# A change to a kernel

A Trainium2 kernel in raw Bass. Each change is traced through the code before it is run; then its result is given, and at the end why.

## The inputs

From the reference program:

~~~python
D_MODEL = 1024
BATCH = 1
SEQ = 256
DEPTH = 2
HG_HEADS = 4
HG_W = D_MODEL // 4
HG_DK = HG_W // HG_HEADS
ML_HEADS = 4
ML_W = D_MODEL // 4
ML_DH = ML_W // ML_HEADS
FX_HEADS = 8
FX_W = D_MODEL // 2
FX_DH = FX_W // FX_HEADS
D_MIX = HG_W + ML_W + FX_W
SPLIT_SIZES = (HG_W, HG_W, HG_W, HG_W, ML_W, ML_W, ML_W, ML_HEADS, ML_HEADS, ML_W, FX_W, FX_W, FX_W, FX_HEADS)
D_IN = 4 * HG_W + 4 * ML_W + 2 * ML_HEADS + 3 * FX_W + FX_HEADS
CONV_K = 4
CHUNK = 64
Q_BLOCK = 128
D_FF = ((8 * D_MODEL // 3 + 127) // 128) * 128
N_EXPERTS = 8
TOP_K = 2
D_FF_EXPERT = 7 * D_MODEL // 2
EXPERT_BLOCK = 256
N_DENSE = (DEPTH + 1) // 2
N_MOE = DEPTH // 2
EPS = 1e-6
kernel_name = "hymba_style_hgrn2_mlstm_fox_moe"
_drawn_inputs = setup_inputs
def setup_inputs(seed: int = 0) -> dict:
    key = jax.random.key(seed)
    ks = jax.random.split(key, 24)
    f32 = jnp.float32
    def nrm(k, shape, scale):
        return jax.random.normal(k, shape, f32) * scale
    return {
        "x": nrm(ks[0], (BATCH, SEQ, D_MODEL), 1.0),
        "attn_norm": 1.0 + nrm(ks[1], (DEPTH, D_MODEL), 0.02),
        "w_in": nrm(ks[2], (DEPTH, D_MODEL, D_IN), D_MODEL ** -0.5),
        "hgrn_lb": nrm(ks[3], (DEPTH, HG_W), 0.5),
        "hgrn_norm": 1.0 + nrm(ks[4], (DEPTH, HG_W), 0.02),
        "mlstm_conv": nrm(ks[5], (DEPTH, CONV_K, 2 * ML_W), CONV_K ** -0.5),
        "mlstm_b_i": nrm(ks[6], (DEPTH, ML_HEADS), 0.1),
        "mlstm_b_f": jnp.linspace(3.0, 6.0, ML_HEADS, dtype=f32)[None, :] + nrm(ks[7], (DEPTH, ML_HEADS), 0.1),
        "mlstm_norm": 1.0 + nrm(ks[8], (DEPTH, ML_W), 0.02),
        "fox_b_f": jnp.linspace(1.0, 6.0, FX_HEADS, dtype=f32)[None, :] + nrm(ks[9], (DEPTH, FX_HEADS), 0.1),
        "w_out": nrm(ks[10], (DEPTH, D_MIX, D_MODEL), D_MIX ** -0.5),
        "ffn_norm": 1.0 + nrm(ks[11], (DEPTH, D_MODEL), 0.02),
        "dense_w_gate": nrm(ks[12], (N_DENSE, D_MODEL, D_FF), D_MODEL ** -0.5),
        "dense_w_up": nrm(ks[13], (N_DENSE, D_MODEL, D_FF), D_MODEL ** -0.5),
        "dense_w_down": nrm(ks[14], (N_DENSE, D_FF, D_MODEL), D_FF ** -0.5),
        "router": nrm(ks[15], (N_MOE, D_MODEL, N_EXPERTS), D_MODEL ** -0.5),
        "moe_w_gate": nrm(ks[16], (N_MOE, N_EXPERTS, D_MODEL, D_FF_EXPERT), D_MODEL ** -0.5),
        "moe_w_up": nrm(ks[17], (N_MOE, N_EXPERTS, D_MODEL, D_FF_EXPERT), D_MODEL ** -0.5),
        "moe_w_down": nrm(ks[18], (N_MOE, N_EXPERTS, D_FF_EXPERT, D_MODEL), D_FF_EXPERT ** -0.5),
        "final_norm": 1.0 + nrm(ks[19], (D_MODEL,), 0.02),
    }
def setup_inputs(seed=0):
    import zlib
    import numpy as np
    out = dict(_drawn_inputs(seed))
    spreads = {}
    factors = {'hgrn_norm': 7.991,
     'mlstm_b_i': 64.0,
     'mlstm_norm': 4.786,
     'final_norm': 22.561,
     'ffn_norm': 2.864}
    for name, (base, spread) in spreads.items():
        noise = np.random.default_rng([zlib.crc32(name.encode()), seed]).standard_normal(out[name].shape)
        drawn = base * np.exp(spread * noise) if base else spread * noise
        out[name] = __import__('jax').numpy.asarray(drawn.astype(out[name].dtype))
    for name, factor in factors.items():
        out[name] = (out[name] * factor).astype(out[name].dtype)
    return out
~~~

## The kernel

This version passes the check below. Parts that the changes do not touch are left out, as marked.

~~~python
from contextlib import ExitStack
import concourse.bass as bass
# ... lines 3 to 8 stand in the diff
AX = mybir.AxisListType
EPS = 1e-6
BIG = 1e30
BANK = 512
def kernel_body(nc, x, attn_norm, w_in, hgrn_lb, hgrn_norm, mlstm_conv, mlstm_b_i,
# ... lines 14 to 16 left out
    _, SEQ, D = x.shape
    DEPTH = w_in.shape[0]
    T = SEQ // P
    KD = D // P
    HW = hgrn_norm.shape[1]
    FW = D - 2 * HW
    DH = 64
    NH = HW // DH
# ... lines 25 to 27 left out
    NE = router.shape[2]
# ... lines 29 to 38 left out
    SLABS = [[(HF0, HW), (HQ0, HW)], [(MQ0, 2 * HW)], [(FQ0, FW)], [(FK0, FW)], [(FV0, FW)],
             [(MV0, HW), (MO0, HW)], [(HI0, 2 * HW)]]
    FEATURE_MAJOR = [True, True, True, True, False, False, False]
    NHALF = 2 * len(SLABS)
    STEPS = NHALF - 2
# ... lines 44 to 60 stand in the diff
            return ctx.enter_context(nc.sbuf_tensor(name, shape, dt))
        def sem(name):
            return ctx.enter_context(nc.semaphore(name))
        ps = [ctx.enter_context(nc.psum_tensor(f"bank{i}", [P, BANK], F32)) for i in range(8)]
# ... lines 65 to 72 stand in the diff
        PT = last_slot[:, 3072:4096]
        OM = last_slot[:, 0:1024].rearrange("p (t h d) -> p t h d", t=T, h=2 * NH)
        SQ = last_slot[:, 1024:2048].rearrange("p (t h d) -> p t h d", t=T, h=2 * NH)
# ... lines 76 to 98 stand in the diff
        MM = sb("MM", [P, 2 * P])
        LM = sb("LM", [P, 8, P])
        SEL = sb("SEL", [NH, NH, P])
        mhalf = sb("mhalf", [P, 2 * NH])
        PR = sb("PR", [68, P])
        PC = sb("PC", [P, 68])
# ... lines 105 to 108 left out
        LB = sb("LB", [P, 5, 2])
# ... lines 110 to 120 left out
        PCa = PC[:, 0:16].rearrange("p (l c) -> p l c", l=DEPTH)
        PCf = PC[:, 16:32].rearrange("p (l c) -> p l c", l=DEPTH)
        PCc = PC[:, 32:64].rearrange("p (l j c) -> p l j c", l=DEPTH, j=CK)
# ... lines 124 to 149 stand in the diff
        s_prT = sem("param_rows_turned")
        s_pc = sem("param_cols_ready")
        s_lb = sem("lower_bound_steps")
# ... lines 153 to 157 left out
        s_xt = sem("normalised_turned")
        s_hT = sem("hT_ready")
        s_res = sem("residual_added")
# ... lines 161 to 189 left out
        s_S = sem("attn_scores")
# ... lines 191 to 222 left out
        s_lg = sem("router_logits")
        s_rt = sem("routing_steps")
        s_rx = sem("routing_exp")
        s_rk = sem("routing_ranks")
# ... lines 227 to 243 stand in the diff
        s_gi = sem("mlstm_g_turned")
        s_fr = sem("residual_final")
# ... lines 246 to 251 stand in the diff
        RT_DIFF = RT_CHOSEN + 1
        block = ctx.enter_context(nc.Block())
        @block.sync
        def _(sp):
            sp.dma_start(X[:, :, :], x[0].rearrange("(t p) d -> p t d", p=P)).then_inc(s_x, 16)
            sp.dma_start(PR[0:16, :], attn_norm.rearrange("l (c p) -> (l c) p", p=P)).then_inc(s_par, 16)
            sp.dma_start(PR[16:32, :], ffn_norm.rearrange("l (c p) -> (l c) p", p=P)).then_inc(s_par, 16)
            sp.dma_start(PR[32:64, :], mlstm_conv.rearrange("l j (c p) -> (l j c) p", p=P)).then_inc(s_par, 16)
            sp.dma_start(PR[64:68, :], hgrn_lb.rearrange("l (c p) -> (l c) p", p=P)).then_inc(s_par, 16)
            for l in range(DEPTH):
                for src, c0, n in ((mlstm_b_i, 0, NH), (mlstm_b_f, NH, NH), (fox_b_f, 2 * NH, NFH)):
                    sp.dma_start(GB[:, l, c0:c0 + n], src[l:l + 1, :].to_broadcast([P, n])).then_inc(s_par, 16)
                wi = w_in[l].rearrange("(k p) n -> p k n", p=P)
                sp.dma_start(WG[:, l, :, 0:2 * NH], wi[:, :, MI0:MI0 + 2 * NH]).then_inc(s_par, 16)
                sp.dma_start(WG[:, l, :, 2 * NH:16], wi[:, :, FF0:FF0 + NFH]).then_inc(s_par, 16)
            def slot(s, k, n):
                return ring[:, s * SLOT:s * SLOT + k * n].rearrange("p (k n) -> p k n", k=k)
            released = {}
            def claim(u):
                if u - RING in released:
                    sp.wait_ge(*released[u - RING])
                return u % RING
            def columns(u, w, pieces):
                s, at = claim(u), 0
# ... lines 276 to 281 left out
            def rows(u, w, r0, n):
                s = claim(u)
                sp.dma_start(slot(s, n // P, D), w[r0:r0 + n, :].rearrange("(j p) n -> p j n", p=P))\
                    .then_inc(w_loaded[s], LOADED)
            for l in range(DEPTH):
                u = unit_base[l]
                for i, pieces in enumerate(SLABS):
                    columns(u + i, w_in[l], pieces)
                    released[u + i] = (s_pp, NHALF * l + 2 * i + 2)
                    if l == 0 and i == 0:
                        for ll in range(DEPTH):
                            sp.dma_start(HNG[:, ll, 0:HW], hgrn_norm[ll:ll + 1, :].to_broadcast([P, HW])).then_inc(s_par, 16)
                            sp.dma_start(HNG[:, ll, HW:], mlstm_norm[ll:ll + 1, :].to_broadcast([P, HW])).then_inc(s_par, 16)
                        sp.dma_start(RW[:, :, :], router[0].rearrange("(k p) e -> p k e", p=P)).then_inc(s_par, 16)
# ... lines 296 to 300 left out
                if l == 0:
                    for c0, n in DCH:
                        columns(u, dense_w_gate[0], [(c0, n)])
                        columns(u + 1, dense_w_up[0], [(c0, n)])
                        rows(u + 2, dense_w_down[0], c0, n)
                        blocks = (c0 + n) // P
# ... lines 307 to 337 stand in the diff
            sp.wait_ge(s_lg, 1)
            sp.dma_start(fgain, final_norm.rearrange("(a d) -> a d", a=1).to_broadcast([P, D])).then_inc(s_fg, 16)
            for t in range(T):
                sp.wait_ge(s_fin, t + 1)
                sp.dma_start(out[0, t * P:(t + 1) * P, :], XN[:, t, :]).then_inc(s_out, 16)
            sp.wait_ge(s_out, 16 * T)
        @block.gpsimd
        def _(pool):
# ... lines 346 to 350 left out
            def select(ap, op, pattern, base, mult, fill):
                pool.wait_ge(s_cst, n[0])
                done(pool.affine_select(out=ap, in_=ap, compare_op=op, fill=fill, base=base,
                                        pattern=pattern, channel_multiplier=mult))
# ... lines 355 to 390 left out
            for l in range(DEPTH):
# ... lines 392 to 395 left out
                for k in range(1, LEVELS):
# ... lines 397 to 402 left out
                    pool.tensor_tensor(KDk[:, k % 2, :], HK[:, :], DX[:, k % 2, :], ALU.mult).then_inc(s_kd, 1)
                pool.wait_ge(s_gr, l + 1)
                pool.tensor_scalar(G2[:, :, NH:, :], G2[:, :, NH:, :], 0.5, 0.5, ALU.mult, ALU.add).then_inc(s_g2, 1)
                pool.wait_ge(s_g2, 2 * l + 1)
                g2 = G2[:, :, :, :].rearrange("p t h d -> p t (h d)")
                pool.tensor_tensor(g2, g2, HNG[:, l, :].unsqueeze(1).to_broadcast([P, T, 2 * HW]), ALU.mult).then_inc(s_g2, 1)
                for t in range(T):
                    pool.wait_ge(s_hs, T * l + t + 1)
                    pool.tensor_scalar(hs[:, 1, t, :], hs[:, 0, t, :], 1.0 / DH, EPS, ALU.mult, ALU.add).then_inc(s_hr0, 1)
# ... lines 412 to 417 stand in the diff
        def _(act):
            def square_sums(i):
                if i == 0:
                    act.wait_ge(s_x, 16)
# ... lines 422 to 429 stand in the diff
                b = ps[i % 2]
                two = b[:, :].rearrange("p (c t) -> p c t", c=2)
                t = i % 2
                if i == 0:
                    act.copy(FZ, b[:, :]).then_inc(s_pe, 1)
                elif i == 1:
                    act.copy(HQ[:, :], b[:, :]).then_inc(s_pe, 1)
                elif i in (2, 3):
                    act.wait_ge(s_pad, l + 1)
                    act.copy(MR[:, 2 * t:2 * t + 2, CK - 1:], two).then_inc(s_pe, 1)
                elif i in (4, 5):
                    act.mul(FQ[:, 2 * t:2 * t + 2, :], two, SCALE).then_inc(s_pe, 1)
                elif i in (6, 7):
                    act.copy(FK[:, 2 * t:2 * t + 2, :], two).then_inc(s_pe, 1)
                elif i in (8, 9):
                    act.copy(FV[:, t, :], b[:, :]).then_inc(s_pe, 1)
                elif i in (10, 11):
                    act.copy(VM[:, t, :, 0:DH], b[:, 0:HW].rearrange("p (h d) -> p h d", h=NH))
                    act.copy(G2[:, t, NH:, :], b[:, HW:].rearrange("p (h d) -> p h d", h=NH)).then_inc(s_pe, 1)
# ... lines 449 to 489 left out
            for l in range(DEPTH):
# ... lines 491 to 501 left out
                else:
                    for c in range(2):
                        ins = act.activation(HK[:, 256 * c:256 * c + 256], NK[:, 256 * c:256 * c + 256], ACT.Exp,
                                             scale=-1.0, bias=LB[:, 3, c:c + 1])
# ... lines 506 to 531 left out
                act.activation(G2[:, :, NH:, :], G2[:, :, NH:, :], ACT.Tanh, scale=0.5).then_inc(s_gr, 1)
                act.wait_ge(s_ho, l + 1)
                act.copy(OM[:, :, 0:NH, :], ps[0][:, :].rearrange("p (t h d) -> p t h d", t=T, h=NH)).then_inc(s_oc, 1)
# ... lines 535 to 543 left out
                act.copy(mixT[:, 0:4, 0:P], ps[3][:, :].rearrange("p (c t) -> p c t", c=4)).then_inc(s_me, 1)
                square_sums(2 * l + 1)
                if l == 0:
                    for i in range(DFF // P):
                        act.wait_ge(s_gu, i + 1)
# ... lines 549 to 575 stand in the diff
        def _(dve):
            def bc(ap, shape):
                return ap.to_broadcast(shape)
            def normalise(i):
                dve.wait_ge(s_rms, i + 1)
                for t in range(T):
                    dve.tensor_scalar(XN[:, t, :], X[:, t, :], st[:, i, 1, t:t + 1], None, ALU.mult).then_inc(s_xn, 1)
            def turned(i, gain):
                for b in range(4):
                    t, c = b // 2, 4 * (b % 2)
                    dve.wait_ge(s_xt, 4 * i + b + 1)
                    dve.tensor_tensor(hT[:, c:c + 4, t * P:(t + 1) * P], ps[b][:, :].rearrange("p (c t) -> p c t", c=4),
                                      bc(gain[:, c:c + 4].unsqueeze(2), [P, 4, P]), ALU.mult).then_inc(s_hT, 1)
            def add_residual(ready):
                for n in range(2):
                    for t in range(T):
                        ready(n, t)
                        xs = X[:, t, n * BANK:(n + 1) * BANK]
                        dve.tensor_tensor(xs, xs, ps[4 + 2 * n + t][:, :], ALU.add).then_inc(s_res, 1)
# ... lines 595 to 667 left out
            for l in range(DEPTH):
# ... lines 669 to 747 left out
                for t in range(T):
# ... lines 749 to 754 left out
                    dve.tensor_tensor(OM[:, t, NH:, :], ps[1 + t][:, 0:NH * 65].rearrange("p (h e) -> p h e", h=NH)[:, :, 0:DH],
                                      bc(dn[:, 1, t, :].unsqueeze(2), [P, NH, DH]), ALU.mult).then_inc(s_oh, 1)
                for t in range(T):
                    dve.wait_ge(s_sq, T * l + t + 1)
                    dve.tensor_reduce(hs[:, 0, t, :], SQ[:, t, :, :], AX.X, ALU.add).then_inc(s_hs, 1)
                for t in range(T):
                    dve.wait_ge(s_hr, T * l + t + 1)
                    dve.wait_ge(s_oh, T * (l + 1))
                    dve.tensor_tensor(OM[:, t, :, :], OM[:, t, :, :], bc(hs[:, 1, t, :].unsqueeze(2), [P, 2 * NH, DH]),
                                      ALU.mult).then_inc(s_on, 1)
                    dve.wait_ge(s_on, T * l + t + 1)
                    dve.wait_ge(s_g2, 2 * l + 2)
                    dve.tensor_tensor(OM[:, t, :, :], OM[:, t, :, :], G2[:, t, :, :], ALU.mult).then_inc(s_og, 1)
                dve.wait_ge(s_mt, T * l + 2)
                dve.tensor_copy(mixT[:, 0:4, P:SEQ], ps[0][:, :].rearrange("p (c t) -> p c t", c=4)).then_inc(s_me1, 1)
                add_residual(lambda n, t: dve.wait_ge(s_wo, 4 * l + 2 * n + t + 1))
                normalise(2 * l + 1)
                turned(2 * l + 1, PCf[:, l, :])
                if l == 0:
                    for i in range(DFF // P):
                        dve.wait_ge(s_sg, i + 1)
                        if i >= 4:
# ... lines 777 to 782 stand in the diff
                step[0] += 1
                dve.wait_ge(s_rt, step[0])
            def row(r):
                return RT[:, r, :].rearrange("p (t e) -> p t e", t=T)
            def top(src, eq, cs, first, v):
# ... lines 788 to 827 left out
            def by_job(dst, src):
                then(dve.tensor_tensor(oh[1], oh[0], bc(src.unsqueeze(1), full), ALU.mult))
                then(dve.tensor_reduce(dst, oh[1], AX.X, ALU.add))
            by_job(JB[:, 2, :], cidx[:, 1, :])
            then(dve.tensor_copy(jobs[:, 0:16], JB[:, 2, :]))
            dve.tensor_copy(jobs[:, 16:17], JB[:, 1, 15:16]).then_inc(s_jl, 1)
# ... lines 834 to 865 stand in the diff
            for t in range(T):
                dve.wait_ge(s_xn, 2 * (2 * DEPTH) + t + 1)
                dve.tensor_tensor(XN[:, t, :], XN[:, t, :], fgain, ALU.mult).then_inc(s_fin, 1)
        @block.tensor
        def _(pe):
            def turn(i):
                for b in range(4):
                    t, c0 = b // 2, 4 * (b % 2)
# ... lines 874 to 876 left out
                    ins.then_inc(s_xt, 1)
            def wslot(s, k, n):
                return ring[:, s * SLOT:s * SLOT + k * n].rearrange("p (k n) -> p k n", k=k)
            def unit(u, k, n):
                pe.wait_ge(w_loaded[u % RING], LOADED * (u // RING + 1))
                return wslot(u % RING, k, n)
            def project(l, i):
# ... lines 884 to 888 left out
                if FEATURE_MAJOR[s]:
                    for f in range(2):
                        c0 = (2 * (i % 2) + f) * P
# ... lines 892 to 922 left out
            def attn_scores(l, g):
                if g == 0:
                    pe.wait_ge(s_e0, 8 * (l + 1))
                    pe.wait_ge(s_pe, NHALF * l + 8)
                    pe.wait_ge(s_ls, 2 * l + 2)
                else:
                    pe.wait_ge(s_ex, 3 * l + g)
                heads = range(NFH) if g == 0 else range(4 * (g - 1), 4 * g)
                w, qt = (P, 0) if g == 0 else (SEQ, 1)
                for h in heads:
                    p, c = h % 2, h // 2
                    r = slice(DH * p, DH * p + DH)
                    o = ps[4 + p][:, (c * w) % BANK:(c * w) % BANK + w]
                    nlf = GA[:, 2, :, 2 * NH + h:2 * NH + h + 1]
                    pe.matmul(o, FQ[r, c, qt * P:(qt + 1) * P], FK[r, c, 0:w], start=True, stop=False)
                    if g:
                        pe.matmul(o[:, P:], nlf[:, 1, :].to_broadcast([P, P]), UO[:, 0:P], start=False, stop=False,
                                  skip_group_check=True)
                    pe.matmul(o[:, w - P:], ident[:, :], NM[:, :], start=False, stop=False, skip_group_check=True)
                    ins = pe.matmul(o, nlf[:, 0, :].to_broadcast([P, P]), UO[:, 0:w], start=False, stop=True)
                ins.then_inc(s_S, 1)
# ... lines 944 to 971 left out
            for l in range(DEPTH):
# ... lines 973 to 984 left out
                pe.matmul(ps[7][:, 36:40], UO[:, 0:P], GA[:, 1, 1, NH:2 * NH], start=False, stop=True).then_inc(s_cb, 1)
                for k in range(STEPS):
# ... lines 987 to 992 left out
                    if k == 2:
# ... lines 994 to 997 left out
                        for h in range(NH):
                            ins = pe.matmul(ps[4 + h // 2][:, (h % 2) * SEQ:(h % 2 + 1) * SEQ], SEL[:, h, :], gT[:, :],
                                            start=True, stop=True)
                        ins.then_inc(s_gb, 1)
                    if k < LEVELS:
# ... lines 1003 to 1013 stand in the diff
                        pe.wait_ge(s_lc, LEVELS * (l + 1))
                        for h in range(NH):
                            c, p = h // 2, h % 2
                            r = slice(DH * p, DH * p + DH)
                            ins = pe.matmul(ps[2 + p][:, c * SEQ:(c + 1) * SEQ], MC[r, 2 + c, 0:P], MC[r, c, :],
# ... lines 1019 to 1067 left out
                if l == 0:
                    NB = DFF // P
                    ub = len(SLABS) + 2
                    def down(i):
# ... lines 1072 to 1092 left out
                    down(NB - 2)
                    down(NB - 1)
            for t in range(T):
                for k in range(KD):
# ... lines 1097 to 1102 stand in the diff
            pe.matmul(ps[7][:, 40:48], UO[:, P:], m[0], start=True, stop=False)
# ... lines 1104 to 1166 stand in the diff
def kernel(**inputs):
    import numpy as _np
    import concourse.bacc as _bacc
# ... lines 1170 to 1177 left out
    shape = _np.shape(inputs['x'])
# ... lines 1179 to 1182 left out
~~~

## The check

Each version is built for the chip and then run in the instruction-level simulator with its race detector on. The run must end, and the outputs must be finite and agree with the reference within bounds. A version can fail by a data race, a semaphore race, a deadlock, NaN or inf, wrong values, a read of memory that it has not written, or a refusal by the build. The simulator fills memory that was never written with NaN and refuses most reads of bytes that still belong to an earlier tile.

## Change 1, to the kernel above

~~~diff
--- before.py
+++ after.py
@@ -3,6 +3,7 @@
 from concourse import mybir
 P = 128
 F32 = mybir.dt.float32
+F32R = mybir.dt.float32r
 I32 = mybir.dt.int32
 ALU = mybir.AluOpType
 ACT = mybir.ActivationFunctionType
@@ -44,17 +45,27 @@
     LEVELS = 9
     SLOT = KD * BANK
     RING = 6
-    ERING = RING + 1
     DCH = [(c, min(BANK, DFF - c)) for c in range(0, DFF, BANK)]
     ECH = [(c, BANK) for c in range(0, FE, BANK)]
     LAYER_UNITS = [len(SLABS) + 2 + 3 * len(DCH), len(SLABS) + 2]
     unit_base = [0, LAYER_UNITS[0]]
     UNITS = sum(LAYER_UNITS)
-    JOB_UNITS = 3 * len(ECH)
-    assert UNITS % RING == 0 and JOB_UNITS % ERING == 0
+    NCH = len(ECH)
+    ORDER = []
+    for c in range(NCH):
+        ORDER += [("gate", c, 0), ("gate", c, 1), ("up", c, 0), ("up", c, 1)]
+        if c:
+            ORDER += [("down", c - 1, 0), ("down", c - 1, 1)]
+    ORDER += [("down", NCH - 1, 0), ("down", NCH - 1, 1)]
+    AT = {piece: q for q, piece in enumerate(ORDER)}
+    NPC = len(ORDER)
+    PIECE = SLOT // 2
+    RAW = 7
+    SPLIT = 3
+    assert UNITS % RING == 0 and NPC % RAW == 0 and NPC % SPLIT == 0
     LOADED = 32
-    PER_JOB = JOB_UNITS // ERING
-    uses_before = [UNITS // RING] * RING + [0]
+    SHARED = 42240
+    MAXJOBS = NE + 2 * SEQ // (P + 1)
     NCAND = 2 * NE
     with ExitStack() as ctx:
         def sb(name, shape, dt=F32):
@@ -65,8 +76,19 @@
         X = sb("X", [P, T, D])
         XN = sb("XN", [P, T, D])
         hT = sb("hT", [P, KD, SEQ])
-        ring = sb("ring", [P, ERING * SLOT])
-        last_slot = ring[:, RING * SLOT:ERING * SLOT]
+        shared = -(-nc.sbuf_base // 32) * 32
+        sb("arena", [P, SHARED])
+        taken = {"layers": 0, "experts": 0}
+        def phase(which, name, shape, dt=F32):
+            at = taken[which]
+            n = 1
+            for d in shape[1:]:
+                n *= d
+            taken[which] = at + (n + 7) // 8 * 8
+            assert taken[which] <= SHARED, (which, name)
+            return nc.alloc_sbuf_tensor_at(name, shape, dt, offset=shared + 4 * at)
+        ring = phase("layers", "ring", [P, RING * SLOT])
+        last_slot = phase("layers", "attention", [P, 4096])
         FQ = last_slot[:, 0:1024].rearrange("p (c t) -> p c t", c=4)
         FK = last_slot[:, 1024:2048].rearrange("p (c t) -> p c t", c=4)
         FV = last_slot[:, 2048:3072].rearrange("p (t n) -> p t n", t=T)
@@ -76,23 +98,23 @@
         XNf = XN[:, :, :].rearrange("p t d -> p (t d)")
         FZ, TMP, LS, NK = (XNf[:, i * 512:(i + 1) * 512] for i in range(4))
         PP = [XNf[:, g * 1024:(g + 1) * 1024] for g in range(2)]
-        HQ = sb("HQ", [P, 512])
-        HK = sb("HK", [P, 512])
-        LF = sb("LF", [P, 512])
-        B = sb("B", [P, 512])
-        DX = sb("DX", [P, 2, 512])
-        QD = sb("QD", [P, 2, 512])
-        KDk = sb("KDk", [P, 2, 512])
-        SC = sb("SC", [P, 2, 4, P])
-        SX = sb("SX", [P, 2, 2, P])
-        HV = sb("HV", [P, T, HW])
-        MC = sb("MC", [P, 4, SEQ])
-        ER = sb("ER", [P, NH * 384])
+        HQ = phase("layers", "HQ", [P, 512])
+        HK = phase("layers", "HK", [P, 512])
+        LF = phase("layers", "LF", [P, 512])
+        B = phase("layers", "B", [P, 512])
+        DX = phase("layers", "DX", [P, 2, 512])
+        QD = phase("layers", "QD", [P, 2, 512])
+        KDk = phase("layers", "KDk", [P, 2, 512])
+        SC = phase("layers", "SC", [P, 2, 4, P])
+        SX = phase("layers", "SX", [P, 2, 2, P])
+        HV = phase("layers", "HV", [P, T, HW])
+        MC = phase("layers", "MC", [P, 4, SEQ])
+        ER = phase("layers", "ER", [P, NH * 384])
         MR = ER[:, 0:4 * (SEQ + 3)].rearrange("p (c t) -> p c t", c=4)
         E = ER[:, :].rearrange("p (c q n) -> p c q n", c=2, q=2)
-        VM = sb("VM", [P, T, NH, DH + 1])
-        G2 = sb("G2", [P, T, 2 * NH, DH])
-        mixT = sb("mixT", [P, KD, SEQ])
+        VM = phase("layers", "VM", [P, T, NH, DH + 1])
+        G2 = phase("layers", "G2", [P, T, 2 * NH, DH])
+        mixT = phase("layers", "mixT", [P, KD, SEQ])
         ident = sb("ident", [P, P])
         UO = sb("UO", [P, 2 * P])
         NM = sb("NM", [P, P])
@@ -124,26 +146,38 @@
         PCl = PC[:, 64:68].rearrange("p (l c) -> p l c", l=DEPTH)
         SG = [XNf[:, i * 256:(i + 1) * 256] for i in range(4)]
         HT = [XNf[:, 1024 + i * 256:1280 + i * 256] for i in range(4)]
-        xeT = MC[:, :, :].rearrange("p a b -> p (a b)").rearrange("p (c s) -> p c s", c=KD)
-        hid = [HV[:, :, :].rearrange("p a b -> p (a b)"), HQ[:, :]]
-        hidT = [HK[:, :], LF[:, :]]
-        ye = mixT[:, 0:4, :].rearrange("p a b -> p (a b)")
-        sil = [DX[:, 0, :], DX[:, 1, :]]
-        selS = mixT[:, 4, :].rearrange("p (t s) -> p t s", t=T)
-        selG = mixT[:, 5, :].rearrange("p (t s) -> p t s", t=T)
-        selGT = mixT[:, 6, :]
+        raw = phase("experts", "raw", [P, RAW, PIECE])
+        high = phase("experts", "high", [P, SPLIT, PIECE], F32R)
+        low = phase("experts", "low", [P, SPLIT, PIECE], F32R)
+        XGh = phase("experts", "XGh", [P, T, D], F32R)
+        XGl = phase("experts", "XGl", [P, T, D], F32R)
+        egain = phase("experts", "egain", [P, D])
+        xeh = phase("experts", "xeh", [P, KD, P], F32R)
+        xel = phase("experts", "xel", [P, KD, P], F32R)
+        sil = phase("experts", "sil", [P, 2, BANK])
+        hid = phase("experts", "hid", [P, 2, BANK])
+        hdh = phase("experts", "hdh", [P, 2, BANK], F32R)
+        hdl = phase("experts", "hdl", [P, 2, BANK], F32R)
+        yeh = phase("experts", "yeh", [P, D], F32R)
+        yel = phase("experts", "yel", [P, D], F32R)
+        selS = phase("experts", "selS", [P, T, P])
+        selR = phase("experts", "selR", [P, T, P], F32R)
+        selT = phase("experts", "selT", [P, SEQ], F32R)
+        gcol = phase("experts", "gcol", [P, T])
+        gslot = phase("experts", "gslot", [P, 1])
         fgain = hT[:, 0:4, :].rearrange("p a b -> p (a b)")
         iota = sb("iota", [P, P])
         cidx = sb("cidx", [P, 2, 16])
-        RT = sb("RT", [P, 12, 16])
+        RT = phase("experts", "RT", [P, 12, 16])
         RV = sb("RV", [P, 8, T])
-        RC = sb("RC", [P, 4, T, 16])
-        OH = QD[:, 0, :].rearrange("p (i n) -> p i n", i=2)
+        RC = phase("experts", "RC", [P, 4, T, 16])
+        OH = phase("experts", "OH", [P, 2, 256])
         JB = sb("JB", [P, 5, 16])
         jobs = sb("jobs", [P, 32], I32)
         s_x = sem("x_loaded")
         s_par = sem("params_loaded")
-        w_loaded = [sem(f"slot{i}_loaded") for i in range(ERING)]
+        w_loaded = [sem(f"slot{i}_loaded") for i in range(RING)]
+        raw_loaded = [sem(f"raw{i}_loaded") for i in range(RAW)]
         s_fg = sem("final_gain_loaded")
         s_out = sem("out_stored")
         s_cst = sem("consts_ready")
@@ -227,17 +261,25 @@
         s_jl = sem("job_list")
         s_sel = sem("job_selection")
         s_gx = sem("job_gathered")
-        s_xe = sem("job_tokens")
-        s_sgT = sem("job_selection_turned")
-        s_sgc = sem("job_selection_copied")
-        s_eg = sem("expert_gate")
-        s_eu = sem("expert_up")
+        s_sT = sem("job_selection_turned")
+        s_sTc = sem("job_selection_copied")
+        s_eg0 = sem("expert_gain_loaded")
+        s_xg = sem("tokens_with_gain")
+        s_xgh = sem("tokens_high")
+        s_xgl = sem("tokens_low")
+        s_hi = sem("piece_high")
+        s_lo = sem("piece_low")
+        s_used = sem("piece_used")
+        s_xh = sem("job_tokens_high")
+        s_xl = sem("job_tokens_low")
         s_es = sem("expert_silu")
         s_eh = sem("expert_hidden")
         s_et = sem("expert_hidden_turned")
-        s_ec = sem("expert_hidden_copied")
-        s_ed = sem("expert_down")
-        s_ey = sem("expert_out_copied")
+        s_hh = sem("expert_hidden_high")
+        s_hl = sem("expert_hidden_low")
+        s_yz = sem("expert_out_cleared")
+        s_yh = sem("expert_out_high")
+        s_yl = sem("expert_out_low")
         s_cz = sem("expert_combined")
         s_ca = sem("expert_added")
         s_me1 = sem("mix_turned_copied_tile1")
@@ -246,6 +288,10 @@
         s_fin = sem("final_scaled")
         def halves(ap, k):
             return ap.rearrange("p (n m) -> p n m", m=2 ** k)
+        def nth_piece(j, q):
+            return NPC * j + q + 1
+        def nth_use(j, q):
+            return NPC * j + q + 1 + SPLIT
         consts = []
         NPAR = 16 * (4 + 5 * DEPTH + 2 * DEPTH + 1)
         RT_CHOSEN = 13
@@ -307,31 +353,30 @@
                         released[u] = released[u + 1] = (s_gu, blocks)
                         released[u + 2] = (s_dd, blocks)
                         u += 3
-            def job_released(i, j):
-                sp.wait_ge((s_eg, s_eu, s_ed)[i % 3], j * len(ECH) + i // 3 + 1)
             def job(j, e):
-                for i in range(JOB_UNITS):
-                    s = i % ERING
-                    c0, n = ECH[i // 3]
-                    if i >= ERING:
-                        job_released(i - ERING, j)
-                    elif not isinstance(j, int):
-                        job_released(i + JOB_UNITS - ERING, j - 1)
-                    elif s < RING:
-                        claim(UNITS + s)
+                for q, (kind, c, h) in enumerate(ORDER):
+                    c0, n = ECH[c]
+                    if q >= RAW or not isinstance(j, int):
+                        sp.wait_ge(s_lo, nth_piece(j, q - RAW))
                     else:
+                        claim(UNITS + q // 2)
+                    if kind == "down":
+                        m = n // 2
+                        src = moe_w_down[0, bass.ds(e, 1), c0 + h * m:c0 + (h + 1) * m, :]
+                        k = m // P
+                    else:
+                        m = D // 2
+                        w = moe_w_gate if kind == "gate" else moe_w_up
+                        src = w[0, bass.ds(e, 1), h * m:(h + 1) * m, c0:c0 + n]
+                        k = m // P
+                    sp.dma_start(raw[:, q % RAW, :].rearrange("p (k n) -> p k n", k=k),
+                                 src.rearrange("o (k p) n -> p (o k) n", p=P)).then_inc(raw_loaded[q % RAW], 16)
+                    if isinstance(j, int) and q == RAW - 1:
                         sp.wait_ge(s_res, 12)
-                    if i % 3 < 2:
-                        w = (moe_w_gate, moe_w_up)[i % 3]
-                        src = w[0, bass.ds(e, 1), :, c0:c0 + n].rearrange("o (k p) n -> p (o k) n", p=P)
-                        dst = slot(s, KD, n)
-                    else:
-                        src = moe_w_down[0, bass.ds(e, 1), c0:c0 + n, :].rearrange("o (j p) n -> p (o j) n", p=P)
-                        dst = slot(s, n // P, D)
-                    sp.dma_start(dst, src).then_inc(w_loaded[s], LOADED)
+                        sp.dma_start(egain[:, :], ffn_norm[DEPTH - 1:DEPTH, :].to_broadcast([P, D])).then_inc(s_eg0, 16)
             job(0, 0)
             sp.wait_ge(s_jl, 1)
-            njobs = sp.value_load(jobs[0:1, 16:17], min_val=2, max_val=NCAND)
+            njobs = sp.value_load(jobs[0:1, 16:17], min_val=2, max_val=MAXJOBS)
             with sp.Fori(1, njobs) as j:
                 e = sp.value_load(jobs[0:1, bass.ds(j, 1)], min_val=0, max_val=NE - 1)
                 job(j, e)
@@ -412,6 +457,10 @@
                     pool.wait_ge(s_hr0, T * l + t + 1)
                     pool.tensor_tensor(hs[:, 1, t, :], hs[:, 1, t, :], mhalf[:, :], ALU.pow).then_inc(s_hr, 1)
                 inv_rms(2 * l + 1)
+            pool.wait_ge(s_eg0, 16)
+            for t in range(T):
+                pool.wait_ge(s_xt, 4 * (2 * DEPTH - 1) + 2 * t + 2)
+                pool.tensor_tensor(XN[:, t, :], XN[:, t, :], egain[:, :], ALU.mult).then_inc(s_xg, 1)
             inv_rms(2 * DEPTH)
         NCONST = consts[0]
         @block.scalar
@@ -422,8 +471,6 @@
                 elif i < 2 * DEPTH:
                     act.wait_ge(s_res, 4 * i)
                 for t in range(T):
-                    if i == 2 * DEPTH:
-                        pass
                     act.activation(XN[:, t, :], X[:, t, :], ACT.Square, accum_out=st[:, i, 0, t:t + 1]).then_inc(s_ss, 1)
             def evacuate(l, i):
                 act.wait_ge(s_pp, NHALF * l + i + 1)
@@ -549,27 +596,50 @@
                         if i >= 4:
                             act.wait_ge(s_ht, i - 3)
                         act.activation(SG[i % 4], ps[i % 4][:, 0:SEQ], ACT.Silu).then_inc(s_sg, 1)
+            def tokens_high(j):
+                for b in range(2):
+                    act.wait_ge(s_gx, 2 * j + b + 1)
+                    act.copy(xeh[:, 4 * b:4 * b + 4, :], ps[2 + b][:, :].rearrange("p (c s) -> p c s", c=4)).then_inc(s_xh, 1)
+            def out_high(j):
+                act.wait_ge(s_sTc, j + 1)
+                for n in range(2):
+                    act.activation(yeh[:, n * BANK:(n + 1) * BANK], ps[4 + n][:, :], ACT.Copy,
+                                   scale=gslot[:, 0:1]).then_inc(s_yh, 1)
+            for t in range(T):
+                act.wait_ge(s_xg, t + 1)
+                act.copy(XGh[:, t, :], XN[:, t, :]).then_inc(s_xgh, 1)
             act.wait_ge(s_rt, RT_DIFF)
             act.activation(RV[:, 3, :], RV[:, 2, :], ACT.Exp).then_inc(s_rx, 1)
+            tokens_high(0)
             act.wait_ge(s_jl, 1)
-            njobs = act.value_load(jobs[0:1, 16:17], min_val=2, max_val=NCAND)
-            NCH = len(ECH)
+            njobs = act.value_load(jobs[0:1, 16:17], min_val=2, max_val=MAXJOBS)
             with act.Fori(0, njobs) as j:
-                act.wait_ge(s_sgT, j + 1)
-                act.copy(selGT, ps[4][:, 0:SEQ]).then_inc(s_sgc, 1)
-                for c in range(NCH):
-                    act.wait_ge(s_eg, j * NCH + c + 1)
-                    if c >= 2:
-                        act.wait_ge(s_eh, j * NCH + c - 1)
-                    act.activation(sil[c % 2], ps[2 * (c % 2)][:, :], ACT.Silu).then_inc(s_es, 1)
-                    if c >= 1:
-                        act.wait_ge(s_et, j * NCH + c)
-                        act.copy(hidT[(c - 1) % 2], ps[6][:, :]).then_inc(s_ec, 1)
-                act.wait_ge(s_et, j * NCH + NCH)
-                act.copy(hidT[(NCH - 1) % 2], ps[6][:, :]).then_inc(s_ec, 1)
-                for n in range(2):
-                    act.wait_ge(s_ed, j * NCH + NCH)
-                    act.copy(ye[:, n * BANK:(n + 1) * BANK], ps[4 + n][:, :]).then_inc(s_ey, 1)
+                for q in range(NPC):
+                    act.wait_ge(raw_loaded[q % RAW], 16 * (NPC // RAW) * j + 16 * (q // RAW + 1))
+                    act.wait_ge(s_used, nth_use(j, q - SPLIT))
+                    act.copy(high[:, q % SPLIT, :], raw[:, q % RAW, :]).then_inc(s_hi, 1)
+                    p = q - (SPLIT - 1)
+                    if q == SPLIT - 1:
+                        act.wait_ge(s_used, nth_use(j, -1))
+                        out_high(j)
+                    if q == 9:
+                        act.wait_ge(s_sT, j + 1)
+                        act.copy(gslot[:, :], ps[7][:, SEQ:SEQ + 1])
+                        act.copy(selT[:, :], ps[7][:, 0:SEQ]).then_inc(s_sTc, 1)
+                    if p >= 0 and ORDER[p][0] == "gate" and ORDER[p][2] == 1:
+                        c = ORDER[p][1]
+                        act.wait_ge(s_used, nth_use(j, p))
+                        if c >= 2:
+                            act.wait_ge(s_eh, NCH * j + c - 1)
+                        act.activation(sil[:, c % 2, :], ps[2 * (c % 2)][:, :], ACT.Silu).then_inc(s_es, 1)
+                        if c:
+                            act.wait_ge(s_et, NCH * j + c)
+                            act.copy(hdh[:, (c - 1) % 2, :], ps[6][:, :]).then_inc(s_hh, 1)
+                act.wait_ge(s_et, NCH * j + NCH)
+                act.copy(hdh[:, (NCH - 1) % 2, :], ps[6][:, :]).then_inc(s_hh, 1)
+                tokens_high(j + 1)
+            act.wait_ge(s_used, nth_use(njobs - 1, NPC - 1))
+            out_high(njobs)
             act.wait_ge(s_fr, 1)
             square_sums(2 * DEPTH)
         @block.vector
@@ -777,6 +847,9 @@
                             dve.wait_ge(s_dd, i - 3)
                         dve.tensor_tensor(HT[i % 4], SG[i % 4], ps[i % 4][:, SEQ:2 * SEQ], ALU.mult).then_inc(s_ht, 1)
                     add_residual(lambda n, t: dve.wait_ge(s_dd, DFF // P))
+            for t in range(T):
+                dve.wait_ge(s_xgh, t + 1)
+                dve.tensor_tensor(XGl[:, t, :], XN[:, t, :], XGh[:, t, :].bitcast(F32), ALU.subtract).then_inc(s_xgl, 1)
             step = [0]
             def then(ins):
                 ins.then_inc(s_rt, 1)
@@ -834,32 +907,68 @@
             for q in range(2):
                 for t in range(T):
                     by_job(RC[:, 2 + q, t, :], RC[:, q, t, :])
+            def select(j):
+                for t in range(T):
+                    slot_of = RC[:, 2, t, bass.ds(j, 1)]
+                    dve.tensor_scalar(selS[:, t, :], iota[:, :], slot_of, None, ALU.is_equal)
+                    dve.tensor_scalar(selR[:, t, :], iota[:, :], slot_of, None, ALU.is_equal)
+                    ins = dve.tensor_copy(gcol[:, t:t + 1], RC[:, 3, t, bass.ds(j, 1)])
+                ins.then_inc(s_sel, 1)
+            def tokens_low(j):
+                for b in range(2):
+                    dve.wait_ge(s_xh, 2 * j + b + 1)
+                    dve.tensor_tensor(xel[:, 4 * b:4 * b + 4, :], ps[2 + b][:, :].rearrange("p (c s) -> p c s", c=4),
+                                      xeh[:, 4 * b:4 * b + 4, :].bitcast(F32), ALU.subtract).then_inc(s_xl, 1)
+            def out_low(j):
+                for n in range(2):
+                    dve.wait_ge(s_yh, 2 * j + n + 1)
+                    v = slice(n * BANK, (n + 1) * BANK)
+                    dve.scalar_tensor_tensor(out=yel[:, v], in0=ps[4 + n][:, :], scalar=gslot[:, 0:1],
+                                             in1=yeh[:, v].bitcast(F32), op0=ALU.mult, op1=ALU.subtract).then_inc(s_yl, 1)
+            def add_results(j, i):
+                n, t = i // 2, i % 2
+                dve.wait_ge(s_cz, 4 * j + i + 1)
+                xs = X[:, t, n * BANK:(n + 1) * BANK]
+                dve.tensor_tensor(xs, xs, ps[7][:, :], ALU.add).then_inc(s_ca, 1)
+            def hidden_low(j, c):
+                dve.wait_ge(s_hh, NCH * j + c + 1)
+                dve.tensor_tensor(hdl[:, c % 2, :], ps[6][:, :], hdh[:, c % 2, :].bitcast(F32), ALU.subtract).then_inc(s_hl, 1)
+            dve.memset(gslot[:, :], 0.0)
+            dve.memset(selT[:, :].bitcast(F32), 0.0).then_inc(s_sTc, 1)
+            dve.wait_ge(s_rt, step[0])
+            select(0)
+            tokens_low(0)
             dve.wait_ge(s_jl, 1)
-            njobs = dve.value_load(jobs[0:1, 16:17], min_val=2, max_val=NCAND)
-            NCH = len(ECH)
+            njobs = dve.value_load(jobs[0:1, 16:17], min_val=2, max_val=MAXJOBS)
             with dve.Fori(0, njobs) as j:
-                dve.wait_ge(s_ca, 4 * j)
-                for t in range(T):
-                    slot_of = RC[:, 2, t, bass.ds(j, 1)]
-                    gate_of = RC[:, 3, t, bass.ds(j, 1)]
-                    dve.tensor_scalar(selS[:, t, :], iota[:, :], slot_of, None, ALU.is_equal)
-                    ins = dve.tensor_scalar(selG[:, t, :], iota[:, :], slot_of, gate_of, ALU.is_equal, ALU.mult)
-                ins.then_inc(s_sel, 1)
-                for b in range(2):
-                    dve.wait_ge(s_gx, 2 * j + b + 1)
-                    dve.tensor_tensor(xeT[:, 4 * b:4 * b + 4, :], ps[6 + b][:, :].rearrange("p (c s) -> p c s", c=4),
-                                      bc(PCf[:, 1, 4 * b:4 * b + 4].unsqueeze(2), [P, 4, P]), ALU.mult).then_inc(s_xe, 1)
-                for c in range(NCH):
-                    dve.wait_ge(s_es, j * NCH + c + 1)
-                    dve.wait_ge(s_eu, j * NCH + c + 1)
-                    if c >= 2:
-                        dve.wait_ge(s_et, j * NCH + c - 1)
-                    dve.tensor_tensor(hid[c % 2], sil[c % 2], ps[2 * (c % 2) + 1][:, :], ALU.mult).then_inc(s_eh, 1)
-                for n in range(2):
-                    for t in range(T):
-                        dve.wait_ge(s_cz, 4 * j + 2 * n + t + 1)
-                        xs = X[:, t, n * BANK:(n + 1) * BANK]
-                        dve.tensor_tensor(xs, xs, ps[2 * n + t][:, :], ALU.add).then_inc(s_ca, 1)
+                for q in range(NPC):
+                    dve.wait_ge(s_hi, nth_piece(j, q))
+                    dve.tensor_tensor(low[:, q % SPLIT, :], raw[:, q % RAW, :], high[:, q % SPLIT, :].bitcast(F32),
+                                      ALU.subtract).then_inc(s_lo, 1)
+                    p = q - (SPLIT - 1)
+                    if q == SPLIT - 1:
+                        out_low(j)
+                    if 0 <= p - 1 < 4:
+                        add_results(j, p - 1)
+                    if q == 20:
+                        dve.wait_ge(s_sT, j + 1)
+                        select(j + 1)
+                    if p >= 0 and ORDER[p][2] == 1:
+                        kind, c, _ = ORDER[p]
+                        if kind == "gate" and c:
+                            hidden_low(j, c - 1)
+                        if kind == "up":
+                            dve.wait_ge(s_es, NCH * j + c + 1)
+                            dve.wait_ge(s_used, nth_use(j, p))
+                            if c >= 2:
+                                dve.wait_ge(s_et, NCH * j + c - 1)
+                            dve.tensor_tensor(hid[:, c % 2, :], sil[:, c % 2, :], ps[2 * (c % 2) + 1][:, :], ALU.mult)\
+                                .then_inc(s_eh, 1)
+                hidden_low(j, NCH - 1)
+                tokens_low(j + 1)
+            out_low(njobs)
+            for i in range(4):
+                add_results(njobs, i)
             dve.memset(RV[:, 7, :], 0.0).then_inc(s_fr, 1)
             normalise(2 * DEPTH)
             dve.wait_ge(s_fg, 16)
@@ -1003,11 +1112,9 @@
                         level(l, k)
                     if k >= 9:
                         attn_apply(l, k - 9)
-                    if 7 <= k < 10:
-                        attn_scores(l, k - 7) if k == 7 else None
                     if 8 <= k < 11:
                         attn_turn(l, k - 8)
-                    if 8 <= k < 10:
+                    if 7 <= k < 10:
                         attn_scores(l, k - 7)
                     if k == 10:
                         pe.wait_ge(s_mc, l + 1)
@@ -1097,6 +1204,8 @@
                     ins = pe.matmul(ps[7][:, t * NE:(t + 1) * NE], hT[:, k, t * P:(t + 1) * P], RW[:, k, :],
                                     start=(k == 0), stop=(k == KD - 1))
             ins.then_inc(s_lg, 1)
+            pe.wait_ge(s_res, 12)
+            pe.matmul(ps[0][:, 0:2], ident[:, :], UO[:, 0:2], start=True, stop=True).then_inc(s_used, SPLIT)
             pe.wait_ge(s_rt, RT_CHOSEN)
             m = [RT[:, 10, t * NE:(t + 1) * NE] for t in range(T)]
             pe.matmul(ps[7][:, 32:40], UO[:, 0:P], m[0], start=True, stop=True)
@@ -1104,63 +1213,84 @@
             pe.matmul(ps[7][:, 40:48], UO[:, 0:P], m[1], start=False, stop=True)
             pe.matmul(ps[7][:, 48:56], UO[:, P:], m[0], start=True, stop=False)
             pe.matmul(ps[7][:, 48:56], UO[:, P:], m[1], start=False, stop=True).then_inc(s_rk, 1)
-            pe.wait_ge(s_jl, 1)
-            njobs = pe.value_load(jobs[0:1, 16:17], min_val=2, max_val=NCAND)
-            NCH = len(ECH)
-            with pe.Fori(0, njobs) as j:
-                def expert_unit(i, k, n):
-                    s = i % ERING
-                    pe.wait_ge(w_loaded[s], j * (PER_JOB * LOADED) + LOADED * (uses_before[s] + i // ERING + 1))
-                    return wslot(s, k, n)
-                def turn_hidden(c):
-                    pe.wait_ge(s_eh, j * NCH + c + 1)
-                    if c:
-                        pe.wait_ge(s_ec, j * NCH + c)
-                    for b in range(4):
-                        ins = pe.transpose(ps[6][:, b * P:(b + 1) * P], hid[c % 2][:, b * P:(b + 1) * P], ident[:, :])
-                    ins.then_inc(s_et, 1)
-                def expert_down(c):
-                    w = expert_unit(3 * c + 2, 4, D)
-                    pe.wait_ge(s_ec, j * NCH + c + 1)
-                    for b in range(4):
-                        for n in range(2):
-                            ins = pe.matmul(ps[4 + n][:, :], hidT[c % 2][:, b * P:(b + 1) * P], w[:, b, n * BANK:(n + 1) * BANK],
-                                            start=(c == 0 and b == 0), stop=(c == NCH - 1 and b == 3))
-                    ins.then_inc(s_ed, 1)
+            def gather(j):
                 pe.wait_ge(s_sel, j + 1)
                 for b in range(2):
                     for c in range(4):
+                        v = slice((4 * b + c) * P, (4 * b + c + 1) * P)
+                        for i, (g, t) in enumerate(((XGh, 0), (XGh, 1), (XGl, 0), (XGl, 1))):
+                            ins = pe.matmul(ps[2 + b][:, c * P:(c + 1) * P], g[:, t, v], selR[:, t, :],
+                                            start=(i == 0), stop=(i == 3))
+                    ins.then_inc(s_gx, 1)
+            def combine(j, i):
+                n, t = i // 2, i % 2
+                if i == 0:
+                    pe.wait_ge(s_yl, 2 * j + 2)
+                    pe.wait_ge(s_sTc, j + 1)
+                else:
+                    pe.wait_ge(s_ca, 4 * j + i)
+                st_ = selT[:, t * P:(t + 1) * P]
+                pe.matmul(ps[7][:, :], st_, yeh[:, n * BANK:(n + 1) * BANK], start=True, stop=False)
+                pe.matmul(ps[7][:, :], st_, yel[:, n * BANK:(n + 1) * BANK], start=False, stop=True).then_inc(s_cz, 1)
+            pe.wait_ge(s_xgl, T)
+            gather(0)
+            pe.wait_ge(s_jl, 1)
+            njobs = pe.value_load(jobs[0:1, 16:17], min_val=2, max_val=MAXJOBS)
+            with pe.Fori(0, njobs) as j:
+                def three(o, xh, xl, wh, wl, first, last):
+                    pe.matmul(o, xh, wh, start=first, stop=False)
+                    pe.matmul(o, xh, wl, start=False, stop=False)
+                    return pe.matmul(o, xl, wh, start=False, stop=last)
+                def turn_hidden(c):
+                    pe.wait_ge(s_eh, NCH * j + c + 1)
+                    if c:
+                        pe.wait_ge(s_hl, NCH * j + c)
+                    for b in range(4):
+                        ins = pe.transpose(ps[6][:, b * P:(b + 1) * P], hid[:, c % 2, b * P:(b + 1) * P], ident[:, :])
+                    ins.then_inc(s_et, 1)
+                for q, (kind, c, h) in enumerate(ORDER):
+                    if q == AT["down", NCH - 1, 0]:
+                        turn_hidden(NCH - 1)
+                        gather(j + 1)
+                    if (kind, h) == ("gate", 0):
+                        if c == 0:
+                            pe.wait_ge(s_xl, 2 * j + 2)
+                        elif c >= 2:
+                            pe.wait_ge(s_eh, NCH * j + c - 1)
+                    if (kind, h) == ("down", 0):
+                        if c == 0:
+                            pe.wait_ge(s_yl, 2 * j + 2)
+                        pe.wait_ge(s_hl, NCH * j + c + 1)
+                    pe.wait_ge(s_lo, nth_piece(j, q))
+                    hi, lo = high[:, q % SPLIT, :], low[:, q % SPLIT, :]
+                    if kind == "down":
+                        for b in range(2):
+                            bb_ = 2 * h + b
+                            v = slice(bb_ * P, (bb_ + 1) * P)
+                            for n in range(2):
+                                w = slice(b * D + n * BANK, b * D + (n + 1) * BANK)
+                                ins = three(ps[4 + n][:, :], hdh[:, c % 2, v], hdl[:, c % 2, v], hi[:, w], lo[:, w],
+                                            c == 0 and bb_ == 0, c == NCH - 1 and bb_ == 3)
+                    else:
+                        o = ps[2 * (c % 2) + (kind == "up")][:, :]
+                        for k in range(4):
+                            w = slice(k * BANK, (k + 1) * BANK)
+                            ins = three(o, xeh[:, 4 * h + k, :], xel[:, 4 * h + k, :], hi[:, w], lo[:, w],
+                                        h == 0 and k == 0, h == 1 and k == 3)
+                    ins.then_inc(s_used, 1)
+                    if 1 <= q < 5:
+                        combine(j, q - 1)
+                    if q == 6:
+                        pe.wait_ge(s_ca, 4 * j + 4)
                         for t in range(T):
-                            ins = pe.matmul(ps[6 + b][:, c * P:(c + 1) * P], XN[:, t, (4 * b + c) * P:(4 * b + c + 1) * P],
-                                            selS[:, t, :], start=(t == 0), stop=(t == T - 1))
-                    ins.then_inc(s_gx, 1)
-                for t in range(T):
-                    ins = pe.transpose(ps[4][:, t * P:(t + 1) * P], selG[:, t, :], ident[:, :])
-                ins.then_inc(s_sgT, 1)
-                pe.wait_ge(s_xe, 2 * j + 2)
-                for c in range(NCH):
-                    for r in range(2):
-                        w = expert_unit(3 * c + r, KD, BANK)
-                        if r == 0 and c >= 2:
-                            pe.wait_ge(s_eh, j * NCH + c - 1)
-                        for k in range(KD):
-                            ins = pe.matmul(ps[2 * (c % 2) + r][:, :], xeT[:, k, :], w[:, k, :],
-                                            start=(k == 0), stop=(k == KD - 1))
-                        ins.then_inc((s_eg, s_eu)[r], 1)
-                        if c:
-                            if r == 0:
-                                turn_hidden(c - 1)
-                            else:
-                                if c == 1:
-                                    pe.wait_ge(s_sgc, j + 1)
-                                expert_down(c - 1)
-                turn_hidden(NCH - 1)
-                expert_down(NCH - 1)
-                for n in range(2):
-                    pe.wait_ge(s_ey, 2 * j + n + 1)
-                    for t in range(T):
-                        pe.matmul(ps[2 * n + t][:, :], selGT[:, t * P:(t + 1) * P], ye[:, n * BANK:(n + 1) * BANK],
-                                  start=True, stop=True).then_inc(s_cz, 1)
+                            pe.transpose(ps[7][:, t * P:(t + 1) * P], selS[:, t, :], ident[:, :])
+                        for t in range(T):
+                            ins = pe.matmul(ps[7][:, SEQ:SEQ + 1], selS[:, t, :], gcol[:, t:t + 1], start=(t == 0), stop=(t == T - 1))
+                        ins.then_inc(s_sT, 1)
+                    if (kind, h) == ("gate", 1) and c:
+                        turn_hidden(c - 1)
+            for i in range(4):
+                combine(njobs, i)
 _INS = ['x', 'attn_norm', 'w_in', 'hgrn_lb', 'hgrn_norm', 'mlstm_conv', 'mlstm_b_i', 'mlstm_b_f', 'mlstm_norm',
         'fox_b_f', 'w_out', 'ffn_norm', 'dense_w_gate', 'dense_w_up', 'dense_w_down', 'router', 'moe_w_gate',
         'moe_w_up', 'moe_w_down', 'final_norm']
~~~

### Trace

1. The hunks, in order.
- `F32R` is added.
- `ERING` goes. NCH = 3584/512 = 7, `ORDER` has NPC = 42 pieces, PIECE = 2048, RAW = 7, SPLIT = 3, MAXJOBS = 8 + 512//129 = 11.
- An `arena` of 42240 words is carved twice by `phase`, as "layers" and "experts", both from offset 0.
- The layer buffers move into "layers".
- New "experts" buffers: `raw`, `high`, `low`, `XGh`, `XGl`, `egain` and others, plus `RT`, `RC`, `OH`; `raw_loaded`.
- New semaphores; `nth_piece`, `nth_use`.
- Sync `job` loads half pieces, and `egain` once.
- Pool scales `XN` by `egain`.
- A dead `pass` goes.
- Scalar loop: high halves, Silu, `selT`, `gslot`.
- Vector: `XGl`; loop of low halves and residual adds.
- The `attn_scores` conditions merge.
- Tensor: a matmul into `ps[0]` adds 3 to `s_used`; gather into banks 2 and 3, combine into bank 7.

2. Space. Layers: ring 24576, attention 4096, four of 512, three of 1024, SC 1024, SX 512, HV 512, MC 1024, ER 1536, VM 520, G2 1024, mixT 2048: 41992 words. Experts: raw 14336, high and low 12288, XGh and XGl 4096, egain 1024, xeh and xel 2048, sil, hid, hdh, hdl 4096, yeh and yel 2048, selS, selR, selT 768, gcol and gslot 16, RT 192, RC 128, OH 512: 41552 words. Both fit 42240. The old buffers took 41992 plus QD-hosted views, so growth is about 248 words.

3. Does `raw` overwrite live layer data? `raw` piece q lies at words 2048q, inside ring slot q//2. UNITS = (7+2+18) + 9 = 36, and `claim(36 + q//2)` waits for `released[30 + q//2]`, slot q//2. That matches for q = 0..6. `egain` sits at 30720..31744, over `DX`; its load follows `sp.wait_ge(s_res, 12)`, which needs the last output projection. Closed.

4. `high` spans 14336..20480 (slots 3, 4), `low` 20480..26624 (slot 5, `FQ`/`OM`). Scalar writes `high` only after `s_xg`, which follows `s_eg0` and so `s_res` 12; also `nth_use(0, -3)` = 1 needs the seeding matmul behind `pe.wait_ge(s_res, 12)`. `low` follows `s_hi`. Bank 0 for the seed: the router matmuls before it read `hT`, whose waits are left out.

5. Pool's `XN` scaling waits `s_xt` 14 for t = 0 and 16 for t = 1: `turn(3)` has finished reading each tile. Scalar copy waits `s_xg`, Vector subtract waits `s_xgh`. The final `square_sums(4)` rewrites `XN` after `s_fr`, long after.

6. The piece ring. Sync waits `s_lo >= 42j + q - 6`: for j = 0, q = 7, value 1, piece 0 split; for j = 1, q = 0, value 36, piece 35, slot 0. Scalar waits `raw_loaded` 96j + 16(q//7 + 1), six loads per slot per job, and `s_used >= 42j + q + 1`, which is seed 3 plus use of piece q-3. Tensor waits `s_lo >= 42j + q + 1`. One DMA is in flight per `raw_loaded`, and the seed precedes every piece increment on the same engine. Sound.

7. Is there a cycle? Scalar at q = 2 waits `nth_use(j,-1)` = 42j+3, all of job j-1; Tensor needs pieces already split, and `s_hl` 7j, which follows Scalar's last `hdh` copy of job j-1. Vector `add_results(j, p-1)` at q = 3..6 needs `combine(j, i)` after Tensor q = 1..4, which needs low pieces to q = 4 and `s_ca` of the previous add: available. At the job end, `gather(j+1)` at q = 40 needs `select(j+1)` from Vector q = 20. `turn_hidden(6)` needs `s_eh` 7j+7, from up(6,1) at q = 37, handled at Vector q = 39; Tensor's down(5) pieces 38, 39 need only low 39, issued first. Scalar `hdh` for chunk 6 comes after high 41, which needs use of piece 38. No cycle.

8. Banks. `gather(j+1)` writes banks 2, 3, last used by chunk 5, read before `s_eh` 7j+7 in Vector order. `tokens_high(j+1)` rewrites `xeh` after `s_gx`, which follows all gate and up matmuls; the Trainium skill, "TensorE: Matmul & The Clock Gate", states matmuls complete in program order. gate(1,0) rewrites bank 2 after `s_xl` 2j+2 passed at c = 0. Scalar's bank 7 reads at q = 9: `gslot` copy, then `selT` copy carrying `s_sTc`; the next `combine` waits `s_sTc`.

9. Who writes `yeh` for trip 0? `out_high(0)` at q = 2 reads `ps[4+n]`, holding the last output projection, scaled by `gslot` = 0 from `dve.memset(gslot, 0.0)`. Finite, zero, so `combine(0, i)` adds zeros. But the `gslot` memset carries no increment; `s_sTc` hangs on the following `selT` memset. Vector is strict FIFO, so completion of the second implies the first in the ordinary reading; the risk is small.

10. Rewrite of `gslot` at Scalar q = 9 against Vector's read in `out_low(j)`: `s_sT` j+1 follows `s_ca` 4j+4, which follows `out_low`. Against Scalar's own `out_high` reads: `s_yh` feeds `out_low`, so ordered through the chain. Scalar's `out_high(j+1)` waits `s_sTc` j+2; the `gslot` copy again has no increment of its own. The Trainium skill, "VectorE: DVE Perf Modes", warns that same-engine scalar operands read stale without a wait; a wait and later instructions stand between here.

11. `select(j+1)` rewrites `selS`, `selR`, `gcol` after `s_sT` j+1, which follows `gather(j)` and the transposes. On the last trip it reads `RC[:, 2, t, ds(njobs, 1)]`, index at most 11 of 16, written whole by `by_job`; this explains MAXJOBS. `out_high` overwriting `yeh`: follows all of job j-1's uses, after its combines.

12. Operand legality. `three` and `gather` pair F32R with F32R; the transposes and the `gcol` matmul stay F32, the latter with one output column. `out_low` has one PSUM tensor input. `dve.memset(selT[:, :].bitcast(F32), 0.0)` writes a float32r tensor through a float32 view, and `combine(0, 0)` feeds `selT` to a float32r matmul. Every other F32R operand is written under its own dtype. The Trainium skill, "DMA: Bandwidth & Descriptors", treats float32 into float32r as a cast; whether the build refuses an uncast producer it does not say. Scalar and Vector writes with F32R outputs are all new as well.

13. Aliases. The arena tensors share bytes under different names. Each expert buffer is written under its own name before it is read: `hdh`, `hdl`, `sil`, `hid` per chunk, `yeh` in `out_high(0)`. Most of the routing lines writing `RT`, `RC`, `OH` are left out; `row` suggests partial use only.

14. The `attn_scores` merge keeps the order: k = 7 has no turn, k = 8, 9 turn first.

15. Weighing. Counts agree and no cycle or certain race appears in the printed lines. The risks are possible, not shown: a refusal over float32r operands, chiefly the bitcast memset of `selT`; then the unincremented `gslot` memset and multi-instruction `select`. The riskiest new access is `high` overwriting ring slots, closed by `act.wait_ge(s_used, nth_use(j, q - SPLIT))` with the seed behind `s_res` 12. The forecast is a pass, with a build refusal the main alternative.

Verdict before the run: it passes the check (chance of passing: 50 in 100).

### Result

The version passed the check.

## Why change 1 passed

A near version failed with a data race:

~~~text
PsumBankConflict: PSUM bank conflict (core 0): DVE READ(bank7) and the earlier PE WRITE(bank7) both use PSUM bank 7, partitions 0-31, and nothing orders them: the earlier instruction is PE instruction #1416 and engine DVE is only synchronized with PE instructions through #1415.
Prior Instruction I-4197 :  PE Matmult out=[dt.float32@bank7_set+64:[[512, 128], [1, 2]]] in=[dt.float32@UO_set:[[256, 128], [1, 2]], dt.float32@ident_set:[[128, 128], [1, 128]]] start_tensor_calc=True stop_tensor_calc=True tile_size=(128, 128) tile_position=(0, 0)  update:S[piece_used]+=3
[cut]
~~~

From that version to this one:

~~~diff
--- before.py
+++ after.py
@@ -1206,5 +1206,5 @@
             ins.then_inc(s_lg, 1)
             pe.wait_ge(s_res, 12)
-            pe.matmul(ps[7][:, 64:66], ident[:, :], UO[:, 0:2], start=True, stop=True).then_inc(s_used, SPLIT)
+            pe.matmul(ps[0][:, 0:2], ident[:, :], UO[:, 0:2], start=True, stop=True).then_inc(s_used, SPLIT)
             pe.wait_ge(s_rt, RT_CHOSEN)
             m = [RT[:, 10, t * NE:(t + 1) * NE] for t in range(T)]
~~~

The change adds a matmul that only seeds the piece ring, `.then_inc(s_used, SPLIT)`. It is issued just after `ins.then_inc(s_lg, 1)`, which announces the router logits in `ps[7]`, so a wait on `s_lg` does not cover it. The near version aimed it at `ps[7][:, 64:66]`. The message names that instruction (`bank7_set+64`, two columns, `piece_used` += 3) as PE #1416, and a Vector read of bank 7 synchronized only through #1415. That read is likely the one of the logits, in left-out lines. The columns likely differ: the logits fill 0:16.

The message applies the PSUM bank rule: two engines on one bank and quadrant must be ordered whatever addresses they touch, or the chip raises `PSUM_COLLISION` and colliding reads can return wrong data.

The passing line writes `ps[0][:, 0:2]`. In the printed lines the last reader of bank 0 is `turned(3, ...)`, and the router matmuls consume the `hT` it writes; their waits are left out. The next writer, gate chunk 0, follows in matmul order. The rank matmuls into `ps[7]` stand in both versions behind `pe.wait_ge(s_rt, RT_CHOSEN)`. The pass settles nothing about the chip: not run.

The trace in hindsight. Steps 3 to 8 carried the pass with correct counts, but the seed's bank got one line in step 4, resting on left-out waits, and step 15 named `high` as the riskiest access.
- Step 2, "growth is about 248 words": the old buffers held 41992, plus `RT` 192 and `RC` 128, so 42312; the arena is 42240, 72 fewer.
- Step 9, "the last output projection": the matmuls are left out, but the printed `add_residual` reads `ps[4 + 2 * n + t]` after `s_wo`, which supports it for banks 4 and 5.
- Step 13 rested on left-out routing lines.
- Step 7, "need only low 39": piece 38 also waits for `s_hl` 7j+6, which `hidden_low(j, 5)` raises at Vector q = 37, so there is still no cycle.
- Step 4, `low` over "`FQ`/`OM`": words 24576..26624 also cover `FK`/`SQ`; the same waits close them.

The result settles the doubts of steps 9, 10, 12 and 13 for the build and simulator: the bitcast memset of `selT` and the unincremented `gslot` writes were accepted.

To carry over. When a change adds a dummy matmul only to raise a semaphore, treat its output as a PSUM write: list who reads that bank next and whether their wait comes after the dummy, since disjoint columns of one bank and quadrant still collide.
